# A change to a kernel

A Trainium2 kernel in Tile. Each change is traced through the code before it is run; then its result is given, and at the end why.

## The inputs

From the reference program:

~~~python
D_MODEL = 2048
BATCH = 1
SEQ = 256
DEPTH = 2
CHUNK = 64
EXPAND = 2
D_INNER = EXPAND * D_MODEL
HEAD_DIM = 128
N_HEADS = D_INNER // HEAD_DIM
N_LEFT_CHUNKS = 8
BAND = (N_LEFT_CHUNKS + 1) * CHUNK
REL_CLIP = 256
N_REL = 2 * REL_CLIP + 1
Q_BLOCK = 128
N_A_LAYERS = DEPTH // 2
N_B_LAYERS = DEPTH - N_A_LAYERS
EPS = 1e-6
NEG_INF = -1e30
N_META = 16
D_MIX = D_MODEL
CONV_W = D_MIX // 4
CONV_K = 31
HEAD_DIM_2 = 64
N_HEADS_2 = (D_MIX // 2) // HEAD_DIM_2
N_KV = 4
GROUP = N_HEADS_2 // N_KV
ATT_W = N_HEADS_2 * HEAD_DIM_2
KV_W = N_KV * HEAD_DIM_2
WINDOW = 128
BLOCK = 128
ROT_DIM = HEAD_DIM_2 // 4
ROPE_THETA = 500000.0
LRU_W = D_MIX // 4
LRU_HEADS = 8
LRU_HEAD_DIM = LRU_W // LRU_HEADS
LRU_CONV_K = 4
LRU_C = 8.0
IN_WIDTHS = (CONV_W, CONV_W, CONV_W,
             ATT_W, KV_W, KV_W, ATT_W,
             LRU_W, LRU_W)
IN_TOTAL = sum(IN_WIDTHS)
OUT_IN = CONV_W + ATT_W + LRU_W
LN_EPS = 1e-5
DEEPNORM_ALPHA = (2.0 * DEPTH) ** 0.25
NEG_INF_2 = -1e30
def setup_inputs(seed=0):
    out = dict(first_inputs(seed))
    for name, value in second_inputs(seed + 1).items():
        if name != "x":
            out[name + "_2"] = value
    return out
def setup_inputs(seed=0):
    import zlib
    import numpy as np
    out = dict(_drawn_inputs(seed))
    spreads = {}
    factors = {'a_norm': 8.0,
     'a_rel_bias': 8.0,
     'kv_norm': 8.0,
     'f_w': 2.912,
     'b_norm': 8.0,
     'final_norm': 2.888,
     'ln_in_g_2': 2.863,
     'conv_dw_b_2': 8.0,
     'conv_ln_g_2': 52.633,
     'conv_ln_b_2': 52.553,
     'conv_pw_b_2': 38.531,
     'attn_sinks_2': 48.367,
     'lru_conv_b_2': 8.0,
     'lru_ba_2': 200.0,
     'lru_bx_2': 64.0,
     'ln_in_b_2': 4.008}
    for name, (base, spread) in spreads.items():
        noise = np.random.default_rng([zlib.crc32(name.encode()), seed]).standard_normal(out[name].shape)
        drawn = base * np.exp(spread * noise) if base else spread * noise
        out[name] = __import__('jax').numpy.asarray(drawn.astype(out[name].dtype))
    for name, factor in factors.items():
        out[name] = (out[name] * factor).astype(out[name].dtype)
    return out
~~~

## The kernel

This version passes the check below. Parts that the changes do not touch are left out, as marked.

~~~python
import math
from contextlib import ExitStack
import numpy as np
import concourse.bass as bass
import concourse.tile as tile
from concourse import mybir
from concourse._compat import with_exitstack
F32 = mybir.dt.float32
F32R = mybir.dt.float32r
AF = mybir.ActivationFunctionType
ALU = mybir.AluOpType
AX = mybir.AxisListType
PSUM = bass.MemoryType.PSUM
DRAM = bass.MemoryType.DRAM
P = 128
S = 256
NM = 16
L = S + NM
LW = L + 2
HS = 8 * LW
NFIRST = 16
NI = 3
FIN = [(0, 2), (2, 4), (6, 2), (8, 4), (12, 2), (14, 2)]
TAB = 2 * L + 128 + 416 + 16
FILL = 2500.0
# ... lines 26 to 31 stand in the diff
NH = 32
SC_A = 128.0 ** -0.5
SC_2 = 64.0 ** -0.5
NEG = -1.0e30
LOOK = 3
RAWB = 4
ALPHA = 4.0 ** 0.25
# ... lines 39 to 51 left out
class Estimate:
    SETS = {"Exp": "e", "Ln": "e", "Silu": "s", "Sigmoid": "g", "Sqrt": "q", "Tanh": "e"}
    def __init__(self):
        self.clk = {"pe": 0.0, "dve": 0.0, "act": 0.0, "dma": 0.0, "pool": 0.0}
        self.use, self.base, self.ring, self.act_set, self.done = {}, {}, {}, None, 0.0
    @staticmethod
    def box(ap):
# ... lines 59 to 61 left out
        lo = hi = f0
        for st, n in l[1:]:
            d = st * (n - 1)
            lo, hi = lo + min(d, 0), hi + max(d, 0)
        return ap.tensor.name, p0, p0 + l[0][1], lo, hi + 1
    def alloc(self, tag, bufs, t):
# ... lines 68 to 70 left out
        r.append(t.tensor.name)
    def start(self, eng, ins, outs, cost, lag=60.0):
        s = self.clk[eng]
        for aps, wr in ((ins, False), (outs, True)):
            for ap in aps:
                n, p0, p1, f0, f1 = self.box(ap)
                old = self.base.get(n)
                if wr and old is not None:
                    s = max([s] + [u[4] + lag for u in self.use.get(old, [])])
                for q0, q1, g0, g1, e, w, en in self.use.get(n, []):
# ... lines 81 to 83 left out
        for aps, wr in ((ins, False), (outs, True)):
            for ap in aps:
                n, p0, p1, f0, f1 = self.box(ap)
                u = self.use.setdefault(n, [])
                u.append((p0, p1, f0, f1, e, wr, eng))
                if len(u) > 160:
                    del u[:80]
        self.clk[eng] = self.last = e
        if eng != "pe" or cost > 0:
            self.done = max(self.done, e)
    def cost(self, eng, op, out, ins, k):
# ... lines 95 to 104 left out
        if eng == "act":
            t = 0.0
            f = k.get("func")
            f = self.SETS.get(getattr(f, "name", str(f)).split(".")[-1])
# ... lines 109 to 122 left out
class Lane:
    def __init__(self, est, eng, obj):
        self.est, self.eng, self.obj = est, eng, obj
    def __getattr__(self, op):
        fn = getattr(self.obj, op)
        def call(*a, **k):
            isap = lambda x: hasattr(x, "free_size")
            outs = [k[n] for n in ("out", "accum_out") if isap(k.get(n))]
# ... lines 131 to 133 left out
            est, e = self.est, self.eng
            est.start(e, ins, outs, est.cost(e, op, outs[0], ins, k))
            return fn(*a, **k)
        return call
class Pool:
    def __init__(self, est, pool, bufs=1):
        self.est, self.pool, self.bufs = est, pool, bufs
    def tile(self, shape, dtype, tag=None, name=None, **k):
        t = self.pool.tile(shape, dtype, **({"tag": tag} if tag else {}), name=name, **k)
        self.est.alloc((id(self), tag or name), k.get("bufs", self.bufs), t)
        return t
class Chunk:
    def __init__(self, mm, begin=None, evac=None, spawn=(), need=(), after=()):
        self.mm, self.begin, self.evac = mm, begin, evac
        self.spawn, self.need, self.after = spawn, need, after
class Prog:
    def __init__(self, nc, est, lanes, wstream, raw, hl):
        self.nc, self.est, self.ws, self.raw, self.hl = nc, est, wstream, raw, hl
        self.V, self.SA = lanes
        self.chunks, self.tasks, self.pending = [], [], []
        self.rawt, self.ht, self.loaded = {}, {}, 0
        self.ready, self.said, self.forced, self.later = {}, {}, False, []
    def add(self, c):
        self.chunks.append(c)
    def load(self, i):
        ci, h = divmod(i, 2)
        if ci >= len(self.chunks):
# ... lines 161 to 164 left out
    def ahead(self, i):
        while self.loaded <= i:
            self.load(self.loaded)
            self.loaded += 1
    def high(self, i):
        if i < 2 * len(self.chunks):
# ... lines 171 to 173 left out
    def low(self, i):
        if i < 2 * len(self.chunks):
# ... lines 176 to 178 left out
    def defer(self, f):
        self.later.append(f)
    def spawn(self, g):
        self.tasks.append(g)
        self.ready[g] = self.est.done
        return g
    def advance(self, g):
        keep, self.est.done = self.est.done, 0.0
        said = next(g, "end")
        if self.est.done:
            self.ready[g] = self.est.done
        self.est.done = max(keep, self.est.done)
        self.said[g] = said
        if said == "end":
            self.tasks.remove(g)
        return said
    def step(self, force=False):
        clk = self.est.clk
        late = []
        for g in list(self.tasks):
# ... lines 199 to 205 stand in the diff
                if self.advance(g) != "fill" or force:
                    break
    def force(self):
        self.forced = True
        self.step(True)
        self.forced = False
    def drain(self, names):
        n, named = 0, lambda: [g for g in self.tasks if g.gi_code.co_name in names]
        while named():
            e0 = dict(self.est.clk)
            for g in named():
                while g in self.tasks and self.advance(g) == "fill":
                    pass
            if e0 == self.est.clk:
                self.force()
            n += 1
            assert n < 2000, names
    def run(self):
# ... lines 224 to 228 left out
        for i in range(2 * len(self.chunks)):
            ci, h = divmod(i, 2)
            c = self.chunks[ci]
            self.high(i + LOOK + 1)
            self.low(i + LOOK)
            if h == 0:
                if c.need:
                    self.flush()
                    self.drain(c.need)
                if c.begin:
                    c.begin()
# ... lines 240 to 242 left out
            if h == 1:
                if c.evac:
                    self.pending.append(lambda c=c: (self.drain(c.after), c.evac()))
                for g in c.spawn:
                    self.pending.append(lambda g=g: self.spawn(g()))
        self.flush()
        self.forced = True
        while self.tasks:
            self.step(True)
    def flush(self):
        todo, self.pending, self.later = self.pending + self.later, [], []
        self.est.done = 0.0
# ... lines 255 to 257 left out
def hybrid_kernel(ctx: ExitStack, tc: tile.TileContext, A: dict, stop=None, dump=None):
# ... lines 259 to 262 left out
    rawp = ctx.enter_context(tc.tile_pool(name="rawp", bufs=RAWB))
    hlp = ctx.enter_context(tc.tile_pool(name="hlp", bufs=LOOK + 2))
    com = ctx.enter_context(tc.tile_pool(name="com", bufs=1))
    scope = ctx.enter_context(ExitStack())
    wk = scope.enter_context(tc.tile_pool(name="wk", bufs=1))
    pacc = ctx.enter_context(tc.tile_pool(name="pacc", bufs=3, space=PSUM))
    ps2 = scope.enter_context(tc.tile_pool(name="ps2", bufs=2, space=PSUM))
    ps1 = scope.enter_context(tc.tile_pool(name="ps1", bufs=1, space=PSUM))
    dram = ctx.enter_context(tc.tile_pool(name="dram", bufs=1, space=DRAM))
    est = Estimate()
    V, SA, TE, GP = (Lane(est, e, o) for e, o in (("dve", nc.vector), ("act", nc.scalar), ("pe", nc.tensor), ("pool", nc.gpsimd)))
    const, slot, com, wk, ps1 = (Pool(est, p) for p in (const, slot, com, wk, ps1))
    hlp, pacc, ps2 = Pool(est, hlp, LOOK + 2), Pool(est, pacc, 3), Pool(est, ps2, 2)
    prog = Prog(nc, est, (V, SA), A["wstream"], rawp, hlp)
# ... lines 277 to 279 left out
    def tk(b, kt, c0=0, c1=S):
        return b[kt // 8][:, kt % 8, c0:c1]
    X = new("s0", "X", F32)
# ... lines 283 to 300 left out
    st = {}
    def mm3(acc, wt, j, mH, mL, first, last):
        H, Lo, w = wt[:, 0], wt[:, 1], slice(128 * j, 128 * j + 128)
        TE.matmul(acc, H[:, w], mH, start=first, stop=False)
        TE.matmul(acc, H[:, w], mL, start=False, stop=False)
        TE.matmul(acc, Lo[:, w], mH, start=False, stop=last)
    def mm2(acc, wt, j, both, mH, first, last):
        w = slice(128 * j, 128 * j + 128)
        two = [lambda: TE.matmul(acc[:, 0:512], wt[:, 0, w], both, start=first, stop=last),
               lambda: TE.matmul(acc[:, 256:512], wt[:, 1, w], mH, start=False, stop=False)]
        for f in two if first else two[::-1]:
            f()
    def fchunk(src, evac, n=None, kt0=0, first=True, last=True, key="acc", **kw):
        def begin():
            if first:
                st[key] = pacc.tile([P, 512], F32, tag="acc", name="acc")
        def mm(h, wt):
            for j in range(8):
                kt = kt0 + 8 * h + j
                f, l = first and h == 0 and j == 0, last and h == 1 and j == 7
                if n is None:
                    mm2(st[key], wt, j, *src(kt), f, l)
                else:
                    mm3(st[key][:, :n], wt, j, *src(kt), f, l)
                if j < 7 and j % MID == MID - 1:
                    prog.step()
        def ev():
            evac(st_acc.pop())
        st_acc = []
        def mm_(h, wt):
            mm(h, wt)
            if h == 1 and last:
                st_acc.append(st[key])
        prog.add(Chunk(mm_, begin, ev if last else None, **kw))
    def new4(tags, name):
        return [slot.tile([P, 4, 2, LW], F32R, tag=t + c, name=name + t + c) for t in tags for c in "ab"]
    def part(b, kt, i, n=1):
        t = b[kt // 4]
        return t[:, kt % 4, i, :S] if n == 1 else t[:, kt % 4:kt % 4 + n, i, :S]
    def moving(b):
        return lambda kt: (b[kt // 4][:, kt % 4, :, :S], part(b, kt, 0))
    def vchunk(half, b, evac, **kw):
        def begin():
            if half == 0:
                st["v0"] = pacc.tile([P, 512], F32, tag="acc", name="accv0")
                st["v1"] = pacc.tile([P, 512], F32, tag="acc", name="accv1")
        def mm(h, wt):
            for j in range(4):
                kt = 8 * half + 4 * h + j
                w = slice(256 * j, 256 * j + 256)
                f, l = kt == 0, kt == 15
                for t in range(2):
                    a, k = st[f"v{t}"], slice(128 * t, 128 * t + 128)
                    two = [lambda: TE.matmul(a, part(b, kt, 0)[:, k], wt[:, :, w], start=f, stop=l),
                           lambda: TE.matmul(a[:, 256:512], part(b, kt, 1)[:, k], wt[:, 0, w], start=False, stop=False)]
                    for x in two if f else two[::-1]:
                        x()
        prog.add(Chunk(mm, begin, (lambda: evac(st["v0"], st["v1"])) if half == 1 else None, **kw))
    ssum = com.tile([P, L], F32, tag="ssum", name="ssum")
    def sq_acc(x, first, c0=NM, to=None):
        to = ssum if to is None else to
# ... lines 362 to 374 left out
    rs_b = wk.tile([P, S], F32, tag="rs_b", name="rs_b")
    rs_c = wk.tile([P, 2], F32, tag="rs_c", name="rs_c")
    def rms_stats():
        ps = ps2.tile([P, 512], F32, tag="s", name="ps_st")
        TE.matmul(ps[:, :S], ones, ssum[:, NM:], start=True, stop=True)
        for t in range(2):
            TE.matmul(ps[:, S + t:S + t + 1], ssum[:, NM + 128 * t:NM + 128 * t + 128], ones[:, 0:1], start=True, stop=True)
        yield
        SA.activation(out=rs_b, in_=ps[:, :S], func=AF.Sqrt, scale=1.0 / DM, bias=eps[:, 0:1])
        SA.activation(out=rs_c, in_=ps[:, S:S + 2], func=AF.Sqrt, scale=1.0 / DM, bias=eps[:, 0:1])
        V.reciprocal(out=rs_b, in_=rs_b)
        V.reciprocal(out=rs_c, in_=rs_c)
    def gsplit(name, kt, x, h, lo):
        g = par(name, kt)
        SA.activation(out=h, in_=x, func=AF.Copy, scale=g)
        V.scalar_tensor_tensor(out=lo, in0=x, scalar=g, in1=h.bitcast(F32), op0=ALU.mult, op1=ALU.subtract)
    hA = new4(("s1", "s2"), "hA")
    def prepare(i):
        if i == 0:
            prog.ahead(0)
            for k0 in (4, 8, 12):
                x_load(k0)
                if k0 == 4:
                    prog.ahead(1)
            prog.ahead(2)
            late_consts()
        for kt in range(*((0, 4), (4, 8), (8, 16))[i]) if i < 3 else ():
            gsplit("a_norm", kt, tk(X, kt, NM, L), part(hA, kt, 0), part(hA, kt, 1))
    prog.prepare = prepare
    def first_stats():
        sq = new("s3", "xsq", F32)
        part = [ssum[:, NM:], com.tile([P, L], F32, tag="sq", name="ssum1", bufs=SQB)[:, NM:]]
        for c in range(2):
            SA.activation(out=sq[c][:, :, NM:L], in_=X[c][:, :, NM:L], func=AF.Square)
            yield
            V.tensor_reduce(out=part[c], in_=sq[c][:, :, NM:L].rearrange("p k t -> p t k"), axis=AX.X, op=ALU.add)
        V.tensor_tensor(out=part[0], in0=part[0], in1=part[1], op=ALU.add)
        yield
        yield from rms_stats()
    cur = {}
    def both(acc, t=None, p=P):
        if t is None:
            t = wk.tile([P, S], F32, tag="evb", name="evb")[:p]
        V.tensor_copy(out=t, in_=acc[:p, S:])
        V.tensor_tensor(out=t, in0=acc[:p, :S], in1=t, op=ALU.add)
        return t
    def evq(i, scale):
        def f(acc):
            if i == 0:
                cur["q"] = wk.tile([P, 2, S], F32, tag="q", name="q")
            V.scalar_tensor_tensor(out=cur["q"][:, i], in0=both(acc), scalar=scale, in1=rs_b, op0=ALU.mult, op1=ALU.mult)
        return f
    def evk(i, key):
        def f(acc):
            if i == 0:
                cur[key] = wk.tile([P, 2, S], F32, tag=key, name=key)
            V.tensor_tensor(out=cur[key][:, i], in0=both(acc), in1=rs_b, op=ALU.mult)
        return f
    def evv(*acc):
        v = cur["v"] = wk.tile([P, 2, S], F32, tag="v", name="v")
        for t in range(2):
            both(acc[t], v[:, t])
        def scale():
            for t in range(2):
                SA.activation(out=v[:, t], in_=v[:, t], func=AF.Copy, scale=rs_c[:, t:t + 1])
            lo = split("vs", v[:, 0])
            prog.defer(lambda vs=cur["vs"]: (lo(), cur.update(vnew=(v, vs, est.last))))
        prog.defer(scale)
    def scores(i):
        q, k = cur["q"], cur["k"]
        s = ps2.tile([P, 512], F32, tag="s", name="s")
        TE.matmul(s[:, 0:128], q[:, i, 0:128], k[:, i, 0:128], start=True, stop=True)
        qs, ks = cur["qs"], cur["ks"]
# ... lines 448 to 453 left out
    def split(key, x):
        t = cur[key] = wk.tile([P, 2] + list(x.shape[1:]), F32R, tag=key, name=key)
# ... lines 456 to 480 left out
    def pv_mm(i, pt, v):
        o = ps2.tile([P, 512], F32, tag="o", name="o")
        d = slice(128 * i, 128 * i + 128)
        (v, vs), ps = v, cur["pts"]
# ... lines 485 to 487 left out
    def att_core(add, op):
        lo = [split("qs", cur["q"][:, :, 128:256]), split("ks", cur["k"])]
        yield
        for f in lo:
# ... lines 492 to 494 left out
        yield
        e0 = softmax(s0, *add[0], op)
        yield
        s1 = scores(1)
        t0 = transposes(e0)
        yield
# ... lines 501 to 507 stand in the diff
        t1 = transposes(e1)
        yield
        pt = pt_evac(t1)
        yield
        cur["o"] = o + [pv_mm(1, pt, v)]
    def bias_load(g):
        b = wk.tile([P, 2, S], F32, tag="bias", name="bias", bufs=2)
        t = A["rel"]
        src = bass.AP(tensor=t.tensor, offset=t.offset + 2 * g * 513 + 129, ap=[[1, P], [513, 2], [1, S]])
# ... lines 517 to 520 left out
    def att_a(g):
        def att_task():
            b = cur.pop("bias")
            if g + 1 < 16:
                cur["bias"] = bias_load(g + 1)
            yield from att_core([(b[:, i, 127::-1], b[:, i, 255::-1]) for i in range(2)], ALU.add)
        return att_task
    def gate_a(g):
        def gate_task():
            gt = cur["g"]
            SA.activation(out=gt, in_=gt, func=AF.Silu)
            yield
            while "o" not in cur:
                yield
            o = cur.pop("o")
# ... lines 536 to 538 left out
            for i in range(2):
                kt = (2 * g + i) % 16
                V.tensor_tensor(out=gt[:, i], in0=o[i][:, :S], in1=gt[:, i], op=ALU.mult)
                H = part(og[g // 8], kt, 0)
                SA.copy(out=H, in_=gt[:, i])
                V.tensor_tensor(out=part(og[g // 8], kt, 1), in0=gt[:, i], in1=H.bitcast(F32), op=ALU.subtract)
        return gate_task
    combm = com.tile([P, NM], F32, tag="combm", name="combm")
# ... lines 547 to 553 stand in the diff
        yield
        ps = ps1.tile([P, 512], F32, tag="t", name="ps_m")
        TE.matmul(ps[:, 0:NM], ones, r[:, 0], start=True, stop=True)
        yield
        SA.activation(out=r[:, 0], in_=ps[:, 0:NM], func=AF.Copy, scale=1.0 / DM)
        V.tensor_tensor(out=mt, in0=mt, in1=r[:, 0:1].to_broadcast([P, KT, NM]), op=ALU.subtract)
        for c in range(2):
# ... lines 561 to 569 left out
        V.reciprocal(out=combm, in_=combm)
    cur["bias"] = bias_load(0)
    st["fs"] = prog.spawn(first_stats())
    for g in range(16):
        mv = moving(hA)
        fchunk(mv, evq(0, SC_A))
        fchunk(mv, evq(1, SC_A))
# ... lines 577 to 584 stand in the diff
        vchunk(1, hA, evv)
        fchunk(mv, evk(0, "g"))
        fchunk(mv, evk(1, "g"), spawn=[gate_a(g)])
    def ogsrc(kt):
        return moving(og[kt // 16])(kt % 16)
    hkv, hb = [], []
    def add_to(x, acc):
        for a in (acc[:, :S], acc[:, S:]):
            V.tensor_tensor(out=x, in0=a, in1=x, op=ALU.add)
    def ev_x1(m):
        def f(acc):
            x = tk(X, m, NM, L)
            add_to(x, acc)
            if m == 0:
                hkv.extend(new4(("s1", "s2"), "hkv"))
            gsplit("kv_norm", m, x, part(hkv, m, 0), part(hkv, m, 1))
            sq_acc(x, m == 0)
        return f
    for m in range(0, 16, 2):
        for i in range(2):
            fchunk(ogsrc, None, last=False, key=f"acc{i}")
        for i in range(2):
            fchunk(ogsrc, ev_x1(m + i), kt0=16, first=False, key=f"acc{i}", need=("gate_task", "att_task") if m + i == 0 else (),
                   spawn=[rms_stats] if m + i == 15 else [])
    if stop == "A":
        prog.run()
        for c in range(2):
            nc.sync.dma_start(out=dump[:, 8 * c:8 * c + 8], in_=X[c][:, :, NM:L])
        return
    def hb_task():
# ... lines 615 to 621 stand in the diff
    def ev_f(acc):
        z = wk.tile([32, S], F32, tag="f0", name="fz")
        V.tensor_tensor(out=z, in0=both(acc, p=32), in1=rs_b[0:32], op=ALU.mult)
        cur["z"] = z
    def f_task():
        z = cur.pop("z")
        V.tensor_scalar(out=z, in0=z, scalar1=fb, scalar2=None, op0=ALU.add)
        y = wk.tile([32, S], F32, tag="f1", name="fy")
        u = wk.tile([32, S], F32, tag="f2", name="fu")
        w = wk.tile([32, S], F32, tag="f3", name="fw")
# ... lines 632 to 646 left out
        cur["cb"] = cum_load(0)
# ... lines 648 to 654 left out
    def cum_load(g):
        t = wk.tile([P, 2, S], F32, tag="bias", name="cb", bufs=2)
        nc.sync.dma_start(out=t, in_=cumd[2 * g:2 * g + 2, :].partition_broadcast(P))
        return t
    cmask = wk.tile([P, S], F32, tag="cmask", name="cmask")
    def att_b(g):
        def att_task():
            cb = cur.pop("cb")
            if g + 1 < 16:
                cur["cb"] = cum_load(g + 1)
            d = []
            for i in range(2):
                x = wk.tile([P, 384], F32, tag="dec", name="dec", bufs=2)
                c0, c1 = cumq[:, 0, 2 * g + i:2 * g + i + 1], cumq[:, 1, 2 * g + i:2 * g + i + 1]
                V.scalar_tensor_tensor(out=x[:, 0:128], in0=cb[:, i, 0:128], scalar=c0, in1=cmask[:, 128:], op0=ALU.subtract, op1=ALU.add)
                V.scalar_tensor_tensor(out=x[:, 128:], in0=cb[:, i], scalar=c1, in1=cmask, op0=ALU.subtract, op1=ALU.add)
                d.append(x)
            yield from att_core([(x[:, 0:128], x[:, 128:]) for x in d], ALU.subtract)
        return att_task
    ogf = {}
    ogb = {}
    def gate_b(g):
        def gate_task():
            gt = cur["g"]
            SA.activation(out=gt, in_=gt, func=AF.Silu)
            yield
            while "o" not in cur:
                yield
            o = cur.pop("o")
            if g % 8 == 0:
                ogf[g // 8] = new(("s5", "s6")[g // 8], "ogf", F32)
            for i in range(2):
                V.tensor_tensor(out=tk(ogf[g // 8], (2 * g + i) % 16), in0=o[i][:, :S], in1=gt[:, i], op=ALU.mult)
        return gate_task
    def og_split(b):
        def og_task():
            ogb[b] = new4((("s1", "s2"), ("s3", "s4"))[b], f"ogb{b}")
            for kt in range(0, KT, 2):
                x, h, lo = ogf[b][kt // 8][:, kt % 8:kt % 8 + 2, :S], part(ogb[b], kt, 0, 2), part(ogb[b], kt, 1, 2)
                SA.copy(out=h, in_=x)
                V.tensor_tensor(out=lo, in0=x, in1=h.bitcast(F32), op=ALU.subtract)
                yield
        return og_task
    def cm_load():
        nc.sync.dma_start(out=cmask, in_=A["cmask"])
        yield
    kvsrc, bsrc = moving(hkv), moving(hb)
    fchunk(kvsrc, ev_f, after=("rms_stats",), spawn=[f_task, cm_load, hb_task])
# ... lines 703 to 712 stand in the diff
        return moving(ogb[kt // 16])(kt % 16)
    banks = [0.0] * 5
    def get():
        while not (banks and (prog.forced or min(banks) <= est.clk["pe"])):
            yield
        return bank()
    def bank():
        t = banks.pop(banks.index(min(banks)))
        b = B2["ps"].tile([P, 512], F32, tag="g", name="bank")
        est.use[b.tensor.name] = [(0, P, 0, 512, t, True, "")]
        return b
    def take():
        while not banks:
            prog.force()
        return bank()
    def put(b):
        banks.append(est.last)
# ... lines 730 to 734 left out
    def open_block2():
        scope.close()
        B2["ps"] = ctx.enter_context(tc.tile_pool(name="psg", bufs=5, space=PSUM))
        w = Pool(est, ctx.enter_context(tc.tile_pool(name="wk2", bufs=1)))
# ... lines 739 to 751 left out
    def boundary(gname, bname, c0, first, move, slots=None, last=False):
        S_ = {"todo": [], "c": False, "late": []}
        n = L - c0
        def shift_task():
            b = yield from get()
# ... lines 757 to 761 left out
        def fin(m):
            x = tk(X, m, c0, L)
            if first:
# ... lines 765 to 767 left out
            if move:
                y, h, lo, g = tk(X, m, 0, L), tk(B2["hH"], m, 0, L), tk(B2["hL"], m, 0, L), par(gname, m)
                SA.activation(out=h, in_=y, func=AF.Copy, scale=g)
                S_["late"].append(lambda: V.scalar_tensor_tensor(out=lo, in0=y, scalar=g, in1=h.bitcast(F32), op0=ALU.mult, op1=ALU.subtract))
            if last and m == 15:
# ... lines 773 to 775 left out
            S_["late"].append(sq_acc2(x, m == 0, c0, ssum))
            if m == 0:
                SA.copy(out=sumd[:, c0:], in_=x)
            else:
                S_["late"].append(lambda: V.tensor_tensor(out=sumd[:, c0:], in0=sumd[:, c0:], in1=x, op=ALU.add))
# ... lines 781 to 787 left out
        def post(m):
            if not (last and m == 15):
                run_late()
            x = tk(X, m, c0, L)
            if m == 0 and move:
                B2["hH"], B2["hL"] = new(slots[0], "dH"), new(slots[1], "dL")
                for c in range(2):
                    for j, nm in ((L, gname), (L + 1, bname)):
                        p = par(nm, 8 * c, 8).unsqueeze(2)
                        h, lo = B2["hH"][c][:, :, j:j + 1], B2["hL"][c][:, :, j:j + 1]
                        SA.copy(out=h, in_=p)
                        V.tensor_tensor(out=lo, in0=p, in1=h.bitcast(F32), op=ALU.subtract)
            if first:
                S_["late"].append(sq_acc2(x, m == 0, c0, B2["sx2"]))
            if m < 4:
                t = shift[:, c0:]
                if first and m == 0:
                    V.tensor_scalar(out=t, in0=x, scalar1=par("final", m), scalar2=None, op0=ALU.mult)
                elif first:
# ... lines 807 to 811 left out
                if m == 3:
                    S_["g"] = prog.spawn(shift_task())
            S_["todo"].append(m)
            if m > 3:
                while not S_["c"]:
                    prog.advance(S_["g"])
                for _ in range(16 if m == 15 else 2 if m % 3 == 2 else 1):
# ... lines 819 to 822 left out
            else:
                prog.spawn(late_task())
        return post
    def ln_stats(c0, first):
        def ln_task():
            n = L - c0
            b1 = yield from get()
            TE.matmul(b1[:, :n], ones, ssum[:, c0:], start=True, stop=True)
            b2 = yield from get()
            TE.matmul(b2[:, :n], ones, sumd[:, c0:], start=True, stop=True)
            b3 = None
            if first:
                b3 = yield from get()
# ... lines 836 to 844 left out
            if first:
# ... lines 846 to 852 left out
            if first:
# ... lines 854 to 867 left out
    def ev_x2(m):
        post = post_in
        def f(acc):
            if m == 0:
                open_block2()
            x = tk(X, m, NM, L)
            add_to(x, acc)
            post(m)
        return f
    post_in = boundary("lng", "lnb", NM, True, True, ("s5", "s6"))
    for m in range(0, 16, 2):
        for i in range(2):
            fchunk(ogbsrc, None, last=False, key=f"acc{i}")
        for i in range(2):
            fchunk(ogbsrc, ev_x2(m + i), kt0=16, first=False, key=f"acc{i}", need=("att_task", "gate_task", "og_task") if m + i == 0 else (),
                   spawn=[ln_stats(NM, True)] if m + i == 15 else [])
    if stop == "B":
        prog.run()
        return
    def hsrc(c0):
        return lambda kt: (tk(B2["hH"], kt, c0, LW), tk(B2["hL"], kt, c0, LW))
    def carve(ap, off, n, w=L):
        return ap[:, off:off + n * w].rearrange("p (t n) -> p t n", n=w)
    def layer(l):
        cq = 0 if l == 0 else NM
        nq = L - cq
        T = {}
        F = {}
        def flag(f):
            F[f] = est.done
        def wait(*fs):
            while not all(f in F and (prog.forced or F[f] <= est.clk["pe"]) for f in fs):
                yield
# ... lines 901 to 949 left out
        def norm_task():
            comb, nb = T["ab"]
            late = None
            for m in range(16):
                x, g, b = tk(X, m, 0, L), par(gin, m), par(bin_, m)
                h, lo = tk(T["hH"], m, 0, L), tk(T["hL"], m, 0, L)
# ... lines 956 to 961 left out
                late = lambda x=x, h=h, lo=lo: V.tensor_tensor(out=lo, in0=x, in1=h.bitcast(F32), op=ALU.subtract)
# ... lines 963 to 965 left out
        def glu(i):
            def then():
                cv, sg = T["cv"], T["sg"]
                def f():
                    V.tensor_tensor(out=T["cpad"][:, i, 30:], in0=cv, in1=sg, op=ALU.mult)
                    flag(("c", i))
                prog.defer(f)
# ... lines 973 to 979 left out
        def conv_task():
            for i in (0, 2):
                yield from wait(("c", i), ("c", i + 1))
                for k in range(N_CONV):
                    for j in (i, i + 1):
                        o, x = T["cacc"][:, j, :nq], T["cpad"][:, j, k + cq:k + L]
# ... lines 986 to 995 left out
            b = yield from get()
# ... lines 997 to 1006 left out
            b = yield from get()
# ... lines 1008 to 1019 left out
            h, lo = T["caH"], T["caL"] = ca[:, 0:4], ca[:, 4:8]
# ... lines 1021 to 1026 left out
        def pw_mm(h, wt):
            acc = []
            for mo in range(2):
# ... lines 1030 to 1032 left out
                acc.append((2 * h + mo, a))
            def e():
                for i, a in acc:
                    y = T["cg"][:, i, cq:]
                    V.scalar_tensor_tensor(out=y, in0=a[:, :nq], scalar=par(f"pwb{l}", i), in1=y, op0=ALU.add, op1=ALU.mult)
                    put(a)
            prog.pending.append(e)
        def rot(x, c0, name):
            def rot_task():
                b = yield from get()
                TE.matmul(b[:, :L - c0], B2["R"], x[:, c0:], start=True, stop=True)
                yield
                t = B2["wk"].tile([P, L], F32, tag="rt", name="rt", bufs=2)[:, c0:]
                V.tensor_tensor(out=t, in0=b[:, :L - c0], in1=B2["Sn"][:, c0:], op=ALU.mult)
                put(b)
                V.tensor_tensor(out=x[:, c0:], in0=x[:, c0:], in1=B2["C"][:, c0:], op=ALU.mult)
                V.tensor_tensor(out=x[:, c0:], in0=x[:, c0:], in1=t, op=ALU.add)
                flag(name)
            return rot_task
        def v_task():
            for j in range(2):
# ... lines 1054 to 1057 left out
                b = yield from get()
# ... lines 1059 to 1070 left out
            flag("v")
        def att(p):
            def att2_task():
                yield from wait(*[("q", 4 * p + h) for h in range(4)], ("k", p), "v", *(["sc0"] if p else []))
# ... lines 1075 to 1080 left out
                for u in range(9):
                    if u < 8:
                        h, b = divmod(u, 2)
                        bk = yield from get()
# ... lines 1085 to 1087 left out
                        done.append((bk, b, h))
# ... lines 1089 to 1123 left out
                bk = yield from get()
# ... lines 1125 to 1131 left out
                for j in range(2):
                    o = []
                    for b in range(2):
                        x = yield from get()
                        o.append(x)
                    for y in range(j + 1):
                        bks = []
                        for b in range(2):
                            bk = yield from get()
# ... lines 1141 to 1143 left out
                            bks.append(bk)
                        if y == 1:
                            flag(f"sc{p}")
# ... lines 1147 to 1154 left out
                            g = 2 * p + b
                            TE.matmul(o[b][64 * b:64 * b + 64, 128 * h:128 * h + 128], B2["vm"][:, h, 64 * g:64 * g + 64],
                                      pmt[:, 256 * b + 128 * j:256 * b + 128 * j + 128], start=False, stop=h == 3)
                    yield
                    for b in range(2):
                        r = slice(64 * b, 64 * b + 64)
# ... lines 1161 to 1171 stand in the diff
            yield
            bks = []
            for b in range(2):
                bk = yield from get()
                r = slice(64 * b, 64 * b + 64)
                TE.matmul(bk[0:64, 0:NM], qm[r, :], k[r, p, 0:NM], start=True, stop=True)
                bks.append(bk)
# ... lines 1179 to 1197 left out
            bk = yield from get()
# ... lines 1199 to 1205 left out
            for b in range(2):
                x = yield from get()
                o.append(x)
            for b in range(2):
                g = 2 * p + b
                TE.matmul(o[b][64 * b:64 * b + 64, 0:64], B2["vm"][:, 0, 64 * g:64 * g + 64], B2["ptm"][:, b], start=True, stop=True)
            yield
            for b in range(2):
# ... lines 1214 to 1219 stand in the diff
            V.tensor_scalar(out=z[:, 0], in0=lam, scalar1=-1.0, scalar2=None, op0=ALU.mult)
            V.tensor_tensor(out=z[:, 1], in0=z[:, 0], in1=lam, op=ALU.max)
            SA.activation(out=z[:, 1], in_=z[:, 1], func=AF.Exp, scale=-1.0)
            yield
            log1p(z[:, 2], z[:, 1], z[:, 3])
            V.scalar_tensor_tensor(out=z[:, 0], in0=z[:, 0], scalar=0.0, in1=z[:, 2], op0=ALU.max, op1=ALU.add)
# ... lines 1226 to 1228 left out
        def lru_task():
            xr, r, iv, tmp = T["xr"], T["r"], T["i"], T["tmp"]
            for i in range(4):
                yield from wait(("rx", i))
# ... lines 1233 to 1242 left out
            for j, (dst, bn) in enumerate(((r, "ba"), (iv, "bx"))):
                for i in range(4):
                    b = yield from get()
# ... lines 1246 to 1271 left out
            yield from wait("rg")
            V.tensor_tensor(out=T["rg"][:, :, cq:], in0=xr[:, :, cq:], in1=T["rg"][:, :, cq:], op=ALU.mult)
            flag("lru")
        def silu_rg():
            SA.activation(out=T["rg"][:, :, cq:], in_=T["rg"][:, :, cq:], func=AF.Silu)
            flag("rg")
        def hsplit(src, dst, kt0, n=4):
            h, lo = (T[d][:, kt0:kt0 + n, :nq] if len(src.shape) == 3 else T[d][:, kt0, :nq] for d in dst)
            SA.copy(out=h, in_=src)
            yield
            V.tensor_tensor(out=lo, in0=src, in1=h.bitcast(F32), op=ALU.subtract)
        def ag_dst(t):
            while t > 3 and ("mix", t - 4) not in F:
                prog.force()
# ... lines 1286 to 1292 stand in the diff
            yield from hsplit(a, dst, kt)
        def mix_tiles(pair):
            for k, tag in pair:
                T[k] = slot.tile([P, 8, LW], F32R, tag=tag, name="mix" + k)
        def mix_lo():
            yield from wait("lru")
            mix_tiles((("H0", sd[0] + "a"), ("L0", sd[0] + "b")))
            yield from hsplit(T["rg"][:, :, cq:], ("H0", "L0"), 0)
            yield
            for t in range(4):
                yield from mix_att(t, ("H0", "L0"), 4 + t)
                yield
        def mix_hi():
            yield from wait("sc1")
            mix_tiles((("H1", sd[1] + "a"), ("L1", sd[1] + "b")))
            for t in range(4):
                yield from mix_att(4 + t, ("H1", "L1"), t)
                yield
            yield from wait("pw")
            for i in range(2):
                yield from hsplit(T["cg"][:, 2 * i:2 * i + 2, cq:], ("H1", "L1"), 4 + 2 * i, 2)
        def hs(kt):
            return tk(T["hH"], kt, 0, L), tk(T["hL"], kt, 0, L)
        def hq(kt):
            return tk(T["hH"], kt, cq, L), tk(T["hL"], kt, cq, L)
        mark = lambda f: (lambda: flag(f))
        first_chunk = len(prog.chunks)
        def pchunk(c0, dst, func=AF.Identity, then=None, **kw):
            k = len(prog.chunks) - first_chunk
            if k < NFIRST:
                fchunk(hsrc(c0), ev(c0, dst, func, then), n=LW - c0, **kw)
            else:
                kw["need"] = ("norm_task",) if k == NFIRST else ()
                fchunk(hs if c0 == 0 else hq, ev1(c0, dst, func, then), n=L - c0, **kw)
                if k == NFIRST:
                    c = prog.chunks[-1]
                    bg = c.begin
                    c.begin = lambda: (bg(), begin_scratch())
        for i in range(4):
            pchunk(0, cv_dst, after=("ln_task",) if i == 0 else (), spawn=[norm_task, lru_prep_task, conv_task] if i == 0 else [])
            pchunk(0, sg_dst, AF.Sigmoid, glu(i))
        b0 = prog.chunks[first_chunk]
        ev0 = b0.evac
        b0.evac = lambda: (begin_layer(), ev0())
        for j in range(2):
            pchunk(0, lambda j=j: T["k"][:, j], spawn=[lambda j=j: rot(T["k"][:, j], 0, ("k", j))()])
        for j in range(2):
# ... lines 1340 to 1346 stand in the diff
            pchunk(cq, lambda i=i: T["rg"][:, i, cq:], then=silu_rg if i == 3 else None)
        for i in range(4):
            pchunk(cq, lambda i=i: T["cg"][:, i, cq:], then=silu_cg if i == 3 else None)
        for t in range(8):
            pchunk(cq, lambda t=t: ag_dst(t), AF.Silu, then=mark(("ag", t)), spawn=[mix_lo, mix_hi] if t == 0 else [])
        post = boundary(f"pg{l}", f"pb{l}", cq, False, l == 0, ("s2", "s3"), l == 1)
        def ev_o(m):
            def f(acc):
                x = tk(X, m, cq, L)
# ... lines 1356 to 1358 left out
        def msrc(kt):
            return T["H%d" % (kt // 8)][:, kt % 8, :nq], T["L%d" % (kt // 8)][:, kt % 8, :nq]
# ... lines 1361 to 1365 left out
                    two[m] = pacc.tile([P, 512], F32, tag="acc", name="acct") if m < 3 else take()
# ... lines 1367 to 1377 left out
        for i in range(NI):
            if i == NI - 1:
                prog.add(Chunk(pw_mm, need=("conv_task",), evac=lambda: flag("pw")))
            prog.add(Chunk(two_mm(2 * i, 0), need=("mix_lo",) if i == 0 else ()))
        for i in range(NI):
            prog.add(Chunk(two_mm(2 * i, 1), need=("mix_hi",) if i == 0 else (), evac=two_ev(2 * i)))
        for m in range(2 * NI, 16):
            fchunk(msrc, ev_o(m), n=nq, spawn=[ln_stats(cq, False)] if m == 15 and l == 0 else [])
    layer(0)
    layer(1)
    prog.run()
    b1, b2 = bank(), bank()
    for b, u, w in ((b2, sumd[:, NM:], tk(X, 15, NM, L)), (b1, ssum[:, NM:], B2["sq15"][:, NM:])):
        TE.matmul(b[:, :S], ones, u, start=True, stop=False)
        TE.matmul(b[:, :S], ones, w, start=False, stop=True)
    mean, c = (com.tile([P, L], F32, tag=t, name=t)[:, NM:] for t in ("nb", "comb"))
    SA.activation(out=mean, in_=b2[:, :S], func=AF.Copy, scale=1.0 / DM)
    SA.activation(out=c, in_=b2[:, :S], func=AF.Square, scale=1.0 / DM)
# ... lines 1396 to 1399 left out
    V.scalar_tensor_tensor(out=c, in0=b1[:, :S], scalar=1.0 / DM, in1=c, op0=ALU.mult, op1=ALU.subtract)
# ... lines 1401 to 1442 left out
def pack(w, k0, c0, nk=16, nc_=128):
    b = w[k0:k0 + 128 * nk, c0:c0 + nc_].reshape(nk, 128, nc_).transpose(1, 0, 2)
    return b.reshape(128, nk * nc_)
def layout(inp):
    f = {k: np.asarray(v) for k, v in inp.items()}
    ch = []
    a = f["a_w_in"][0]
    for g in range(16):
        for part in (0, 1):
            for i in (0, 1):
                ch.append(pack(a, 0, part * DI + 256 * g + 128 * i))
        for i in (0, 1):
            ch.append(pack(a, 1024 * i, 2 * DI + 256 * g, 8, 256))
        for i in (0, 1):
            ch.append(pack(a, 0, 3 * DI + 256 * g + 128 * i))
    a = f["a_w_out"][0]
    for m in range(0, 16, 2):
        for i in (0, 1):
            for j in (0, 1):
                ch.append(pack(a, 2048 * i, 128 * (m + j)))
    ch.append(pack(np.concatenate([f["f_w"], np.zeros((DM, 96), np.float32)], axis=1), 0, 0))
    kv, bw = f["kv_w"], f["b_w_in"][0]
# ... lines 1465 to 1475 stand in the diff
            for j in (0, 1):
                ch.append(pack(a, 2048 * i, 128 * (m + j)))
    perm = np.concatenate([64 * (8 * (t // 4) + 4 * b + t % 4) + np.arange(64) for t in range(8) for b in (0, 1)])
    lwt = np.zeros((2, 128, 8, 128), np.float32)
    for l in range(2):
        w = f["w_in_2"][l]
# ... lines 1482 to 1490 left out
        for o in order:
            ch.append(pack(w[:, o], 0, 0))
        wo = f["w_out_2"][l][np.concatenate([np.arange(1536, 2048), 512 + perm, np.arange(512)])]
        for h in range(2):
            for i in range(NI):
                if h == 0 and i == NI - 1:
                    p = f["conv_pw_w_2"][l].reshape(4, 128, 4, 128).transpose(1, 2, 0, 3)
                    ch.append(p.reshape(128, 2048))
                ch.append(np.concatenate([pack(wo, 1024 * h, 128 * m, 8) for m in (2 * i, 2 * i + 1)], axis=1))
        for m in range(2 * NI, 16):
            ch.append(pack(wo, 0, 128 * m))
# ... lines 1502 to 1527 left out
    return {
        "meta": np.ascontiguousarray(f["meta_tokens_2"].T.reshape(16, 128, NM).transpose(1, 0, 2)),
        "lruw": lwt,
        "wstream": np.stack(ch),
# ... lines 1532 to 1537 left out
def kernel(**inputs):
    import concourse.bacc as bacc
    from concourse.bass_utils import run_bass_kernel_spmd
    nc = bacc.Bacc("TRN2", target_bir_lowering=False, num_devices=1, **BACC)
    arrays = {f"in_{k}": np.ascontiguousarray(v) for k, v in layout(inputs).items()}
    A = {k[3:]: nc.dram_tensor(k, v.shape, mybir.dt.from_np(v.dtype), kind="ExternalInput").ap() for k, v in arrays.items()}
    A["out"] = nc.dram_tensor("out", (P, KT, S), F32, kind="ExternalOutput").ap()
# ... lines 1545 to 1548 left out
    return np.ascontiguousarray(o.transpose(2, 1, 0)).reshape(1, S, DM)
~~~

## The check

Each version is built for the chip and then run in the instruction-level simulator with its race detector on. The run must end, and the outputs must be finite and agree with the reference within bounds. A version can fail by a data race, a semaphore race, a deadlock, NaN or inf, wrong values, a read of memory that it has not written, or a refusal by the build. The simulator fills memory that was never written with NaN and refuses most reads of bytes that still belong to an earlier tile. Tile gives a tile its slot at its first write; tiles of one tag take their slots in the order in which the code first writes them, while other ready work may be reordered; a deadlock over slots is found when the kernel is built.

## Change 1, to the kernel above

~~~diff
--- before.py
+++ after.py
@@ -26,6 +26,7 @@
 MID = 4
 SQB = 2
 BACK = 4000.0
+MARG = 400.0
 KT = 16
 DM = 2048
 DI = 4096
@@ -199,7 +200,7 @@
             if self.said.get(g) == "fill":
                 late.append(g)
                 continue
-            if force or (self.ready.get(g, 0.0) <= clk["pe"] and max(clk["dve"], clk["act"]) < clk["pe"] + BACK):
+            if force or (self.ready.get(g, 0.0) + MARG <= clk["pe"] and max(clk["dve"], clk["act"]) < clk["pe"] + BACK):
                 self.advance(g)
         for g in late:
             while clk["dve"] < clk["pe"] + FILL or force:
@@ -501,7 +502,7 @@
         pt = pt_evac(t0)
         e1 = softmax(s1, *add[1], op)
         yield
-        while "vnew" not in cur or not (prog.forced or cur["vnew"][2] <= est.clk["pe"]):
+        while "vnew" not in cur or not (prog.forced or cur["vnew"][2] + MARG <= est.clk["pe"]):
             yield
         v = cur.pop("vnew")[:2]
         o = [pv_mm(0, pt, v)]
@@ -547,7 +548,7 @@
     def meta_task():
         mt = wk.tile([P, KT, NM], F32, tag="dec", name="mt", bufs=2)
         nc.sync.dma_start(out=mt, in_=A["meta"])
-        for _ in range(4):
+        for _ in range(10):
             yield
         r = wk.tile([P, 2, NM], F32, tag="mr", name="mr")
         V.tensor_reduce(out=r[:, 0], in_=mt.rearrange("p k t -> p t k"), axis=AX.X, op=ALU.add)
@@ -577,8 +578,8 @@
         fchunk(mv, evk(0, "k"))
         if g == 0:
             first = [c.evac for c in prog.chunks]
-            for c in prog.chunks[:2]:
-                c.evac, c.begin = None, lambda: st.update(acc=ps2.tile([P, 512], F32, tag="o", name="acc0"))
+            for c, t in zip(prog.chunks, "oos"):
+                c.evac, c.begin = None, lambda t=t: st.update(acc=ps2.tile([P, 512], F32, tag=t, name="acc0"))
             prog.chunks[2].evac, prog.chunks[2].after = (lambda: [e() for e in first]), ("first_stats",)
         fchunk(mv, evk(1, "k"), spawn=[att_a(g)] + ([meta_task] if g == 1 else []))
         vchunk(0, hA, evv)
@@ -615,7 +616,7 @@
         hb.extend(new4(("s3", "s4"), "hb"))
         for kt in range(KT):
             gsplit("b_norm", kt, tk(X, kt, NM, L), part(hb, kt, 0), part(hb, kt, 1))
-            if kt % 2:
+            if kt % 4 == 3:
                 yield
     cumd = dram.tile([NH, S], F32, name="cumd")
     cumq = wk.tile([P, 2, NH], F32, tag="cumq", name="cumq")
@@ -703,10 +704,13 @@
     for g in range(16):
         fchunk(kvsrc, evk(0, "k"))
         fchunk(kvsrc, evk(1, "k"))
-        vchunk(0, hkv, evv)
-        vchunk(1, hkv, evv, spawn=[og_split(0)] if g == 15 else [])
-        fchunk(bsrc, evq(0, SC_A), need=("f_task", "hb_task", "cm_load") if g == 0 else ())
-        fchunk(bsrc, evq(1, SC_A), spawn=[att_b(g)])
+        for x in "vq" if g == 0 else "qv":
+            if x == "v":
+                vchunk(0, hkv, evv)
+                vchunk(1, hkv, evv, spawn=[og_split(0)] if g == 15 else [])
+            else:
+                fchunk(bsrc, evq(0, SC_A), need=("f_task", "hb_task", "cm_load") if g == 0 else ())
+                fchunk(bsrc, evq(1, SC_A), spawn=[att_b(g)])
         fchunk(bsrc, evk(0, "g"))
         fchunk(bsrc, evk(1, "g"), spawn=[gate_b(g)] + ([og_split(1)] if g == 15 else []))
     def ogbsrc(kt):
@@ -1161,11 +1165,10 @@
                         SA.copy(out=q[r, 4 * p:4 * p + 4, NM + 128 * j:NM + 128 * j + 128],
                                 in_=o[b][r, :].rearrange("p (h n) -> p h n", h=4))
                         put(o[b])
-                if cq == 0:
-                    yield from meta_queries(p)
-                flag(f"attm{p}")
+                flag(f"att{p}")
             return att2_task
         def meta_queries(p):
+            yield from wait(*[("q", 4 * p + h) for h in range(4)], ("k", p), "v", *(["attm0"] if p else []))
             q, k, w = T["q"], T["k"], B2["wk"]
             qm = w.tile([P, 64], F32, tag="qm", name="qm")
             SA.copy(out=qm.rearrange("p (h n) -> p h n", h=4), in_=q[:, 4 * p:4 * p + 4, 0:NM])
@@ -1214,6 +1217,7 @@
                 r = slice(64 * b, 64 * b + 64)
                 SA.copy(out=q[r, 4 * p:4 * p + 4, 0:NM], in_=o[b][r, 0:64].rearrange("p (h n) -> p h n", h=4))
                 put(o[b])
+            flag(f"attm{p}")
         def lru_prep_task():
             z = B2["wk"].tile([P, 5, 4], F32, tag="cl", name="cl")
             lam = par(f"lam{l}", 0, 4)
@@ -1286,7 +1290,7 @@
             T["ag", t] = B2["wk"].tile([P, L], F32, tag="agt", name="agt", bufs=4)
             return T["ag", t][:, cq:]
         def mix_att(t, dst, kt):
-            yield from wait(f"attm{t // 4}", ("ag", t))
+            yield from wait(f"att{t // 4}", ("ag", t), *([f"attm{t // 4}"] if cq == 0 else []))
             a = T["q"][:, t, cq:]
             V.tensor_tensor(out=a, in0=a, in1=T["ag", t][:, cq:], op=ALU.mult)
             flag(("mix", t))
@@ -1340,7 +1344,7 @@
             pchunk(0, lambda j=j: T["vf"][:, j], spawn=[v_task] if j == 1 else [])
         for t in range(8):
             pchunk(cq, lambda t=t: T["q"][:, t, cq:],
-                   spawn=[lambda t=t: rot(T["q"][:, t], cq, ("q", t))()] + ([att(t // 4)] if t % 4 == 3 else []))
+                   spawn=[lambda t=t: rot(T["q"][:, t], cq, ("q", t))()] + ([att(t // 4)] + ([lambda t=t: meta_queries(t // 4)] if cq == 0 else []) if t % 4 == 3 else []))
         for i in range(4):
             pchunk(0, lambda i=i: T["rpad"][:, i, 3:], then=mark(("rx", i)), spawn=[lru_task] if i == 0 else [])
         for i in range(4):
@@ -1465,11 +1469,9 @@
     for g in range(16):
         for i in (0, 1):
             ch.append(pack(kv, 0, 256 * g + 128 * i))
-        for i in (0, 1):
-            ch.append(pack(kv, 1024 * i, DI + 256 * g, 8, 256))
-        for part in (0, 1):
-            for i in (0, 1):
-                ch.append(pack(bw, 0, part * DI + 256 * g + 128 * i))
+        v = [pack(kv, 1024 * i, DI + 256 * g, 8, 256) for i in (0, 1)]
+        q, z = ([pack(bw, 0, part * DI + 256 * g + 128 * i) for i in (0, 1)] for part in (0, 1))
+        ch += (v + q if g == 0 else q + v) + z
     a = f["b_w_out"][0]
     for m in range(0, 16, 2):
         for i in (0, 1):
~~~

### Trace

1. The hunks in order.
 - `MARG = 400.0` is a host constant.
 - `step` and the `vnew` wait add MARG to a trace-time test.
 - `meta_task` yields ten times rather than four.
 - The first three chunks take `ps2` tags o, o, s. Before, they took o, o and a `pacc` slot.
 - `hb_task` yields four times rather than eight.
 - Block B for g >= 1 runs k, k, q, q, v, v, g, g.
 - `att2_task` flags `att{p}`, and `meta_queries` becomes its own task that flags `attm{p}`.
 - `mix_att` waits on both flags when `cq == 0`.
 - `layout` reorders the weight chunks.

2. Does MARG starve a task for ever? The step test is `force or (...)` and the `vnew` test has `prog.forced or`. `drain` calls `force()` when no clock moves, and `run` ends with `self.step(True)`. Every wait keeps its forced exit. The margin delays only when instructions are emitted.

3. `meta_task` is spawned at g == 1 of block A and needs more than a dozen advances. More than a hundred chunks follow before `combm` matters. Its `dec` tile has two slots, and the other `dec` user, `att_b`, comes much later. Closed.

4. First chunks: at g == 0, when `first` is built, `prog.chunks` holds evq(0), evq(1) and evk(0), so the zip gives o, o, s. `lambda t=t` binds each tag.
 - `mm` reads `st["acc"]`, which `begin` sets. Each chunk has its own `st_acc`, so the three saved `ev` functions pop their own tiles.
 - Chunk 2's evac runs all three after draining `first_stats`, so `rs_b` is written first.
 - Tag s has two slots: one for this accumulator, one for `ps_st`. The next s tile is `scores(0)` of `att_a(0)`, spawned after chunk 3, and chunk 2's evac is pending ahead of that spawn. Both readers therefore precede the third first write.
 - The o tag is as before. Banks stay 3 + 4 + 1 = 8. No slot cycle.

5. `hb_task` is drained by `need=("f_task", "hb_task", "cm_load")` on evq(0) at g == 0. Fewer yields leave all sixteen parts written first.

6. Weights against chunks, block B. At g = 0 the kernel uses k0 k1 v v q0 q1 z z, and `layout` gives k, then `v + q`, then z. At g = 1, 7 and 15 the kernel uses k0 k1 q0 q1 v v z z, and `layout` gives `q + v`, then z. The generator is unpacked at once, so `part` and `g` are right. The `wstream` indices agree.

7. Does `att_b(g)` still see its own q, k and v? It is spawned after q1, and for g >= 1 v0, v1, g0, g1 and the next k0 follow before `cur["k"]` is replaced. In the old order only g0, g1 and the next k0 did, so for g >= 1 the distance grows.
 - At g = 0, `vnew` comes before the attention task; at g = 1 it comes after. `att_b(0)` is earlier in the task list and pops the value well before `att_b(1)` reaches its wait.
 - For g >= 1 a new `vnew` appears every eight chunks and is popped in between. This is the pattern of block A.
 - `gate_b(g)` binds `cur["g"]` at its own start and pops `o` before the next attention sets it. Closed.

8. At g == 15, `og_split(0)` takes s1/s2, held by `hkv`. Its last readers are in `vchunk(1, hkv, ...)`, and the spawn is queued behind that chunk. The release order is right.

9. Is `ogb[0]` written before it is read? The first two output chunks read `ogb[0]` with no `need`; the drain of `og_task` stands only on the `kt0=16` chunk. Before, four chunks (q0, q1, g0, g1) stood between the spawn and that read. Now two do.
 - The step sites are `j % MID == MID - 1` with `j < 7`, so one per half inside an fchunk. What runs after each half is left out. The `j < 7` guard suggests a step there too.
 - On that reading, the spawn at the end of g0's first half leaves seven steps before the first output chunk, and three more before kt 12.
 - `og_task` does two kt per advance, so kt 0-3 need two advances, kt 4-7 need four by step 8, kt 8-11 need six by step 9, and kt 12-15 need eight by step 10.
 - Two skipped steps are affordable. A third would read an unwritten part.

10. Estimate of the skips. One advance is an ACT copy and a VectorE subtract of 512 fp32 elements. With the Trainium skill's VectorE and ScalarE formulas these are about 594 ns and 613 ns. If fp32r streams one column per cycle, four j of 768 columns take about 1.3 us per step.
 - Eight advances load VectorE with about 4.8 us in a window of about 14 us. The v and g evacuations, the second softmax and the vs split add roughly 5 to 6 us.
 - VectorE thus lags the PE clock and the MARG test normally passes, but the slack is small. The cost lines are left out, so this stays a possible fault, not a shown one.

11. Does `og_split(1)` read kt 14 before `gate_b(15)` writes it? `vnew` comes after two deferrals past the v1 evac, about the end of g1's first half. `o` follows a few steps later, and `og_split(1)` reaches kt 14 on its eighth advance. The gate is spawned before it and needs two advances once `o` exists. Closed by order with margin.

12. `meta_queries(p)` apart from `att2_task`. It now waits for q, k and v itself. It reads `q[..., 0:NM]` and writes the same columns; `att2_task` writes columns from NM on. `attm0` orders the two meta tasks around `B2["ptm"]`. In layer 1 `cq == NM`, nothing is spawned, and `mix_att` omits the flag. `mix_att` touches all of q only after both flags. Closed.

13. Can the five banks lock? `att2_task` holds at most o, o and one bank while asking for another. `meta_queries` holds at most one while asking. That is four, leaving one, and a task with both banks proceeds to `put`. `att(1)` waits for `sc0`, flagged after the last get of `att(0)`. The `take()` calls start after about twenty chunks. Scratch tags in the left-out lines of the two tasks cannot be compared.

14. Weighing: the reorder, the weights, the PSUM tags and the flags agree. The riskiest access is the undrained read of `ogb[0]` by the first output chunk, which rests on step counts rather than on a `need`. The count leaves room for two skips and the load estimate fits, so a pass is somewhat more likely than an unwritten read.

Verdict before the run: it passes the check (chance of passing: 62 in 100).

### Result

The version read memory that it had not written, or went out of bounds.

~~~text
RuntimeError: Attempt to read data for sbuf tensor ogb0s2a_16296 (id: 1965) accessed memory that's potentially conflicting with
  - hkvs2a_7647 (line 143, id: 929)
~~~

## Trying a fix

Step 9 named this fault. `ogb0s2a` is the third `new4` tile, kt 8-11; the read met bytes of `hkvs2a` (id 929), the earlier owner of that slot. The q, v reorder set it off. A drain of `og_split(0)` alone is needed; `og_split(1)` also trusts counts.

~~~diff
--- before.py
+++ after.py
@@ -687,4 +687,5 @@
             for i in range(2):
                 V.tensor_tensor(out=tk(ogf[g // 8], (2 * g + i) % 16), in0=o[i][:, :S], in1=gt[:, i], op=ALU.mult)
+            cur["gb"] = g
         return gate_task
     def og_split(b):
@@ -692,9 +693,13 @@
             ogb[b] = new4((("s1", "s2"), ("s3", "s4"))[b], f"ogb{b}")
             for kt in range(0, KT, 2):
+                while cur.get("gb", -1) < 8 * b + kt // 2:
+                    yield
                 x, h, lo = ogf[b][kt // 8][:, kt % 8:kt % 8 + 2, :S], part(ogb[b], kt, 0, 2), part(ogb[b], kt, 1, 2)
                 SA.copy(out=h, in_=x)
                 V.tensor_tensor(out=lo, in0=x, in1=h.bitcast(F32), op=ALU.subtract)
                 yield
-        return og_task
+        def og_first():
+            yield from og_task()
+        return og_task if b else og_first
     def cm_load():
         nc.sync.dma_start(out=cmask, in_=A["cmask"])
@@ -882,5 +887,5 @@
     for m in range(0, 16, 2):
         for i in range(2):
-            fchunk(ogbsrc, None, last=False, key=f"acc{i}")
+            fchunk(ogbsrc, None, last=False, key=f"acc{i}", need=("og_first",) if m + i == 0 else ())
         for i in range(2):
             fchunk(ogbsrc, ev_x2(m + i), kt0=16, first=False, key=f"acc{i}", need=("att_task", "gate_task", "og_task") if m + i == 0 else (),
~~~

The first output chunk now drains `og_first`, so all sixteen kt of `ogb[0]` are written before its first matmul, whatever MARG skips. The separate name leaves `og_split(1)` to its own drain, and `cur["gb"]` holds that task until `gate_b(15)` has written kt 14. The early flush spawns the last gate half a chunk sooner, which is harmless. A later fault, likely in scratch tiles shared by `meta_queries` and `att2_task`, could still be hidden. Chance of passing: 77 in 100.

The patched version passed the check.

The run confirms that draining `og_first` cures the fault with the reorder and `MARG` kept. It gives up splitting late kt of `ogb[0]` after the first output matmuls are emitted. The `cur["gb"]` wait mends step 11's reliance, but no run tested it alone. "The q, v reorder set it off" is not shown either: no run took back the reorder or `MARG` alone. "half a chunk sooner" and the feared scratch sharing rest on left-out lines; the latter did not show in this run, and the patched version was not run on a chip.

## Why change 1 failed

In the printed `run`, a chunk's `need` drains named tasks before its matmuls; `prog.step()` may pass a task over, and `after` drains only before an evacuation. Before the change, q0, q1, g0 and g1 gave `og_split(0)` enough steps; nothing forced it. The added `MARG` also tightens the test that `step` makes before each unforced advance of `og_split(0)`. A chip would be harmed too: the matmuls that read the unwritten parts are emitted before the splits of those parts, so they multiply old `hkv` data (not run).

The trace in hindsight. Step 9 found the place, then relied on unprinted steps: "The `j < 7` guard suggests a step there too." With `MID = 4` the printed call fires only at j = 3, once per half. If the spawn lands after g0's first half, that gives one site there, two in g1 and one in the first half of the output chunk. Four printed sites then precede kt 8, against six advances needed for kt 8 to 11. If the first output chunk made the failing read, at least four of the trace's own nine steps passed without an advance.

Step 10 let a load estimate stand in for a drain, although the cost lines are left out. The printed code showed before the run that the chunk that first reads `ogb[0]` has no `need`. That alone did not decide the result, since the kernel above passed without it, but the reorder and `MARG` both cut its slack. Step 14 called the undrained read the riskiest access and named no line that closes it. Its "The count leaves room for two skips and the load estimate fits" was false: either some of the counted steps do not exist, or more than two of them were skipped.

Step 11's "Closed by order with margin" was too strong: no wait held `og_split(1)` behind `gate_b(15)`.

To carry over. When a change brings a task's spawn closer to the chunks that read its tiles, or lets fewer of its steps run, check that something forces each write to be emitted before the first read of it, such as a drain of the task by name. A number of optional steps, each of which may be skipped, can happen to suffice in one version, as it did in the kernel above, but it does not force that order in the next.
